# On-chip memory layout section of the two-layer hybrid-attention trunk, with a report of the space it takes

A Trainium2 kernel in raw Bass, reviewed for correctness before it was run.

## The reference

~~~python
import jax, jax.numpy as jnp
from jax import lax
import numpy as np
D_MODEL = 1024
BATCH = 1
SEQ = 512
DEPTH = 2
RMS_EPS = 1e-6
NEG_INF = -1e30
Q_BLOCK = 128
GLA_HEADS = 4
GLA_DK = 64
GLA_DV = 128
GLA_GATE_RANK = 16
GLA_TAU = 16.0
GLA_CHUNK = 64
DSA_HEADS = 4
DSA_HEAD_DIM = 64
IDX_HEADS = 8
IDX_DIM = 32
DSA_TOPK = 256
MLA_HEADS = 4
MLA_Q_RANK = 192
MLA_KV_RANK = 128
MLA_NOPE_DIM = 64
MLA_ROPE_DIM = 32
MLA_V_DIM = 64
MLA_QK_DIM = MLA_NOPE_DIM + MLA_ROPE_DIM
ROPE_THETA = 10000.0
D_FF = 4 * D_MODEL
GLA_WIDTH = GLA_HEADS * GLA_DV
DSA_WIDTH = DSA_HEADS * DSA_HEAD_DIM
MLA_WIDTH = MLA_HEADS * MLA_V_DIM
D_MIX = GLA_WIDTH + DSA_WIDTH + MLA_WIDTH
IN_SPLITS = (
    GLA_HEADS * GLA_DK,
    GLA_HEADS * GLA_DK,
    GLA_WIDTH,
    GLA_WIDTH,
    GLA_GATE_RANK,
    DSA_WIDTH,
    DSA_WIDTH,
    DSA_WIDTH,
    IDX_HEADS * IDX_DIM,
    IDX_DIM,
    IDX_HEADS,
    MLA_Q_RANK,
    MLA_KV_RANK,
    MLA_ROPE_DIM,
)
D_IN = sum(IN_SPLITS)
kernel_name = "hybrid_gla_dsa_mla_parallel_heads"
def rms_norm(x, gain):
    xf = x.astype(jnp.float32)
    y = xf * lax.rsqrt(jnp.mean(xf * xf, axis=-1, keepdims=True) + RMS_EPS)
    return (y * gain.astype(jnp.float32)).astype(x.dtype)
def rotary(x, pos):
    half = x.shape[-1] // 2
    inv_freq = ROPE_THETA ** (-jnp.arange(half, dtype=jnp.float32) / half)
    ang = pos.astype(jnp.float32)[:, None] * inv_freq[None, :]
    cos = jnp.cos(ang)[None, :, None, :]
    sin = jnp.sin(ang)[None, :, None, :]
    xf = x.astype(jnp.float32)
    x1, x2 = xf[..., :half], xf[..., half:]
    return jnp.concatenate([x1 * cos - x2 * sin, x2 * cos + x1 * sin], axis=-1).astype(x.dtype)
def split_columns(proj):
    outs, start = [], 0
    for width in IN_SPLITS:
        outs.append(proj[..., start:start + width])
        start += width
    return outs
def gla_chunked(q, k, v, log_a):
    B, S, H, DK = q.shape
    DV = v.shape[-1]
    C = GLA_CHUNK
    N = S // C
    def chunks(t):
        return t.astype(jnp.float32).reshape(B, N, C, H, t.shape[-1]).transpose(0, 1, 3, 2, 4)
    qc = chunks(q) * (DK ** -0.5)
    kc, vc, gc = chunks(k), chunks(v), chunks(log_a)
    b = jnp.cumsum(gc, axis=3)
    b_end = b[:, :, :, -1:, :]
    q_dec = qc * jnp.exp(b)
    k_inv = kc * jnp.exp(-b)
    causal = jnp.tril(jnp.ones((C, C), dtype=bool))
    scores = jnp.where(causal, jnp.einsum('bnhcd,bnhsd->bnhcs', q_dec, k_inv), 0.0)
    o_intra = jnp.einsum('bnhcs,bnhsv->bnhcv', scores, vc)
    k_end = kc * jnp.exp(b_end - b)
    state_inc = jnp.einsum('bnhcd,bnhcv->bnhdv', k_end, vc)
    chunk_decay = jnp.exp(b_end[:, :, :, 0, :])
    def step(state, inp):
        dec, inc = inp
        return dec[..., None] * state + inc, state
    init = jnp.zeros((B, H, DK, DV), jnp.float32)
    _, s_prev = lax.scan(step, init, (jnp.moveaxis(chunk_decay, 1, 0), jnp.moveaxis(state_inc, 1, 0)))
    s_prev = jnp.moveaxis(s_prev, 0, 1)
    o = o_intra + jnp.einsum('bnhcd,bnhdv->bnhcv', q_dec, s_prev)
    return o.transpose(0, 1, 3, 2, 4).reshape(B, S, H, DV)
def to_blocks(t, nb):
    return jnp.moveaxis(t.reshape((t.shape[0], nb, Q_BLOCK) + t.shape[2:]), 1, 0)
def dsa_attention(q, k, v, iq, ik, iw):
    B, S, H, Dh = q.shape
    L = k.shape[1]
    top_k = min(DSA_TOPK, L // 4)
    nb = S // Q_BLOCK
    key_pos = jnp.arange(L)
    starts = jnp.arange(nb) * Q_BLOCK
    gather = jax.vmap(lambda table, idx: table[idx])
    scale = Dh ** -0.5
    def one_block(args):
        qb, iqb, iwb, t0 = args
        q_pos = t0 + jnp.arange(Q_BLOCK)
        rel = jax.nn.relu(jnp.einsum('bqhd,bsd->bqhs', iqb, ik))
        score = jnp.einsum('bqhs,bqh->bqs', rel, iwb).astype(jnp.float32)
        visible = key_pos[None, :] <= q_pos[:, None]
        score = jnp.where(visible[None], score, NEG_INF)
        _, idx = lax.top_k(score, top_k)
        valid = idx <= q_pos[None, :, None]
        k_sel = gather(k, idx)
        v_sel = gather(v, idx)
        logits = jnp.einsum('bqhd,bqkhd->bqhk', qb, k_sel).astype(jnp.float32) * scale
        logits = jnp.where(valid[:, :, None, :], logits, NEG_INF)
        p = jax.nn.softmax(logits, axis=-1).astype(v.dtype)
        return jnp.einsum('bqhk,bqkhd->bqhd', p, v_sel)
    out = lax.map(one_block, (to_blocks(q, nb), to_blocks(iq, nb), to_blocks(iw, nb), starts))
    return jnp.moveaxis(out, 0, 1).reshape(B, S, H, Dh)
def causal_block_attention(q, k, v):
    B, S, H, Dq = q.shape
    Dv = v.shape[-1]
    L = k.shape[1]
    nb = S // Q_BLOCK
    key_pos = jnp.arange(L)
    starts = jnp.arange(nb) * Q_BLOCK
    scale = Dq ** -0.5
    def one_block(args):
        qb, t0 = args
        q_pos = t0 + jnp.arange(Q_BLOCK)
        logits = jnp.einsum('bqhd,bshd->bhqs', qb, k).astype(jnp.float32) * scale
        visible = key_pos[None, :] <= q_pos[:, None]
        logits = jnp.where(visible[None, None], logits, NEG_INF)
        p = jax.nn.softmax(logits, axis=-1).astype(v.dtype)
        return jnp.einsum('bhqs,bshd->bqhd', p, v)
    out = lax.map(one_block, (to_blocks(q, nb), starts))
    return jnp.moveaxis(out, 0, 1).reshape(B, S, H, Dv)
def token_mix(h, pos, w_in, gla_gate_up, gla_gate_bias, gla_out_norm,
              dsa_q_norm, dsa_k_norm, dsa_out_norm,
              mla_q_latent_norm, mla_kv_latent_norm, mla_w_uq, mla_w_ukv,
              mla_q_norm, mla_k_norm, mla_out_norm, w_out):
    B, S, _ = h.shape
    proj = h @ w_in
    (g_q, g_k, g_v, g_gate, g_lr, d_q, d_k, d_v,
     i_q, i_k, i_w, m_cq, m_ckv, m_kr) = split_columns(proj)
    def heads(t, n):
        return t.reshape(B, S, n, t.shape[-1] // n)
    log_a = jax.nn.log_sigmoid((g_lr @ gla_gate_up + gla_gate_bias).astype(jnp.float32)) / GLA_TAU
    o_gla = gla_chunked(heads(g_q, GLA_HEADS), heads(g_k, GLA_HEADS),
                        heads(g_v, GLA_HEADS), heads(log_a, GLA_HEADS)).astype(h.dtype)
    o_gla = rms_norm(o_gla, gla_out_norm).reshape(B, S, GLA_WIDTH) * jax.nn.silu(g_gate)
    q_d = rms_norm(heads(d_q, DSA_HEADS), dsa_q_norm)
    k_d = rms_norm(heads(d_k, DSA_HEADS), dsa_k_norm)
    v_d = heads(d_v, DSA_HEADS)
    idx_w = i_w * ((IDX_HEADS * IDX_DIM) ** -0.5)
    o_dsa = dsa_attention(q_d, k_d, v_d, heads(i_q, IDX_HEADS), i_k, idx_w)
    o_dsa = rms_norm(o_dsa, dsa_out_norm).reshape(B, S, DSA_WIDTH)
    q_m = heads(rms_norm(m_cq, mla_q_latent_norm) @ mla_w_uq, MLA_HEADS)
    kv_m = heads(rms_norm(m_ckv, mla_kv_latent_norm) @ mla_w_ukv, MLA_HEADS)
    k_nope, v_m = kv_m[..., :MLA_NOPE_DIM], kv_m[..., MLA_NOPE_DIM:]
    k_rope = jnp.broadcast_to(m_kr[:, :, None, :], (B, S, MLA_HEADS, MLA_ROPE_DIM))
    q_m = rms_norm(q_m, mla_q_norm)
    k_m = rms_norm(jnp.concatenate([k_nope, k_rope], axis=-1), mla_k_norm)
    q_m = jnp.concatenate([q_m[..., :MLA_NOPE_DIM], rotary(q_m[..., MLA_NOPE_DIM:], pos)], axis=-1)
    k_m = jnp.concatenate([k_m[..., :MLA_NOPE_DIM], rotary(k_m[..., MLA_NOPE_DIM:], pos)], axis=-1)
    o_mla = causal_block_attention(q_m, k_m, v_m)
    o_mla = rms_norm(o_mla, mla_out_norm).reshape(B, S, MLA_WIDTH)
    return jnp.concatenate([o_gla, o_dsa, o_mla], axis=-1) @ w_out
def squared_relu_mlp(h, w_up, w_down):
    return jnp.square(jax.nn.relu(h @ w_up)) @ w_down
def setup_inputs(seed: int = 0) -> dict:
    key = jax.random.key(seed)
    ks = jax.random.split(key, 24)
    f32 = jnp.float32
    def dense(k, shape, fan_in, scale=1.0):
        return jax.random.normal(k, shape, f32) * (scale * fan_in ** -0.5)
    def gain(k, shape):
        return 1.0 + 0.02 * jax.random.normal(k, shape, f32)
    res_scale = (2 * DEPTH) ** -0.5
    return {
        "x": jax.random.normal(ks[0], (BATCH, SEQ, D_MODEL), f32),
        "attn_norm": gain(ks[1], (DEPTH, D_MODEL)),
        "w_in": dense(ks[2], (DEPTH, D_MODEL, D_IN), D_MODEL),
        "gla_gate_up": dense(ks[3], (DEPTH, GLA_GATE_RANK, GLA_HEADS * GLA_DK), GLA_GATE_RANK),
        "gla_gate_bias": 0.1 * jax.random.normal(ks[4], (DEPTH, GLA_HEADS * GLA_DK), f32),
        "gla_out_norm": gain(ks[5], (DEPTH, GLA_HEADS, GLA_DV)),
        "dsa_q_norm": gain(ks[6], (DEPTH, DSA_HEAD_DIM)),
        "dsa_k_norm": gain(ks[7], (DEPTH, DSA_HEAD_DIM)),
        "dsa_out_norm": gain(ks[8], (DEPTH, DSA_HEADS, DSA_HEAD_DIM)),
        "mla_q_latent_norm": gain(ks[9], (DEPTH, MLA_Q_RANK)),
        "mla_kv_latent_norm": gain(ks[10], (DEPTH, MLA_KV_RANK)),
        "mla_w_uq": dense(ks[11], (DEPTH, MLA_Q_RANK, MLA_HEADS * MLA_QK_DIM), MLA_Q_RANK),
        "mla_w_ukv": dense(ks[12], (DEPTH, MLA_KV_RANK, MLA_HEADS * (MLA_NOPE_DIM + MLA_V_DIM)), MLA_KV_RANK),
        "mla_q_norm": gain(ks[13], (DEPTH, MLA_QK_DIM)),
        "mla_k_norm": gain(ks[14], (DEPTH, MLA_QK_DIM)),
        "mla_out_norm": gain(ks[15], (DEPTH, MLA_HEADS, MLA_V_DIM)),
        "w_out": dense(ks[16], (DEPTH, D_MIX, D_MODEL), D_MIX, res_scale),
        "mlp_norm": gain(ks[17], (DEPTH, D_MODEL)),
        "w_up": dense(ks[18], (DEPTH, D_MODEL, D_FF), D_MODEL),
        "w_down": dense(ks[19], (DEPTH, D_FF, D_MODEL), D_FF, res_scale),
    }
def reference(x, attn_norm, w_in, gla_gate_up, gla_gate_bias, gla_out_norm,
              dsa_q_norm, dsa_k_norm, dsa_out_norm,
              mla_q_latent_norm, mla_kv_latent_norm, mla_w_uq, mla_w_ukv,
              mla_q_norm, mla_k_norm, mla_out_norm, w_out,
              mlp_norm, w_up, w_down):
    pos = jnp.arange(x.shape[1], dtype=jnp.int32)
    for l in range(DEPTH):
        h = rms_norm(x, attn_norm[l])
        x = x + token_mix(h, pos, w_in[l], gla_gate_up[l], gla_gate_bias[l], gla_out_norm[l],
                          dsa_q_norm[l], dsa_k_norm[l], dsa_out_norm[l],
                          mla_q_latent_norm[l], mla_kv_latent_norm[l], mla_w_uq[l], mla_w_ukv[l],
                          mla_q_norm[l], mla_k_norm[l], mla_out_norm[l], w_out[l])
        h = rms_norm(x, mlp_norm[l])
        x = x + squared_relu_mlp(h, w_up[l], w_down[l])
    return x
_drawn_inputs = setup_inputs
def setup_inputs(seed=0):
    import zlib
    import numpy as np
    out = dict(_drawn_inputs(seed))
    spreads = {}
    factors = {'gla_gate_bias': 3.843,
     'gla_out_norm': 6.698,
     'dsa_q_norm': 6.673,
     'dsa_k_norm': 6.726,
     'dsa_out_norm': 6.32,
     'mla_q_latent_norm': 7.266,
     'mla_kv_latent_norm': 4.711,
     'mla_q_norm': 6.879,
     'mla_k_norm': 7.346,
     'mla_out_norm': 5.911,
     'mlp_norm': 3.119}
    for name, (base, spread) in spreads.items():
        noise = np.random.default_rng([zlib.crc32(name.encode()), seed]).standard_normal(out[name].shape)
        drawn = base * np.exp(spread * noise) if base else spread * noise
        out[name] = __import__('jax').numpy.asarray(drawn.astype(out[name].dtype))
    for name, factor in factors.items():
        out[name] = (out[name] * factor).astype(out[name].dtype)
    return out
~~~

## The kernel before

This version passed the check below.

Parts that the change does not touch are left out, as marked.

~~~python
from contextlib import ExitStack
import numpy as np
import concourse.bass as bass
from concourse import mybir
F32 = mybir.dt.float32
F32R = mybir.dt.float32r
ALU = mybir.AluOpType
ACT = mybir.ActivationFunctionType
P = 128
T = 512
D = 1024
KB = D // P
TB = T // P
DEPTH = 2
D_FF = 4096
EPS = 1e-6
NEG = -1e30
TAKEN = -3e38
GLA_H, GLA_DK, GLA_DV, RANK, TAU, CHUNK = 4, 64, 128, 16, 16.0, 64
H, DH = 4, 64
IDX_H, IDX_D = 8, 32
MIXED = [0, 1, 2, 3, 6, 7, 4, 5]
TOPK = min(256, T // 4)
SEL_AT = {1: 0, 2: 2 * P, 3: 5 * P, 4: 9 * P}
Q_RANK, KV_RANK, NOPE, ROPE = 192, 128, 64, 32
QK = NOPE + ROPE
NCHUNK = T // CHUNK
_WIDTHS = [256, 256, 512, 512, RANK, 256, 256, 256, IDX_H * IDX_D, IDX_D, IDX_H, Q_RANK, KV_RANK, ROPE]
_C = np.concatenate([[0], np.cumsum(_WIDTHS)]).tolist()
GQ, GK, GV, GG, GLR, DQ, DK, DV, IQ, IK, IW, CQ, CKV, KR, D_IN = _C
UNITS = ["iq0", "iq1", "small", "dv", "dv", "dv", "cq", "ckv", "dq0", "dq1", "dk0", "dk1",
         "gq0", "gq1", "gk0", "gk1", "gg0", "gg1", "gg2", "gg3", "gv", "gv", "gv", "gv"]
N_IN = len(UNITS)
N_OUT = KB
GROUPS = D_FF // (8 * P)
N_MLP = GROUPS * 16
N_UNIT = N_IN + N_OUT + N_MLP
AHEAD = 2
POOL_LOW = range(6, N_IN)
DVW = H * DH + IDX_H + RANK
DV_BLOCKS = [(0, 3), (3, 6), (6, 8)]
G_ATTN, G_MLP, G_BIAS, G_GLA, G_DQ, G_DK, G_DSA, G_QLAT, G_KVLAT, G_MQ, G_MK, G_MLA, G_MKN = (
    0, 8, 16, 18, 22, 23, 24, 26, 28, 29, 30, 31, 33)
W_GATE = 40
W_UQ = W_GATE + 256
W_UK = W_UQ + 2 * H * P
W_UV = W_UK + H * NOPE
N_PAR = W_UV + H * DH
C_ID = 0
C_BLK = C_ID + P
C_ROT = C_BLK + P
C_EPS = C_ROT + ROPE
C_GM = C_EPS + 1
C_CAUSAL = C_GM + CHUNK
C_SCAN = C_CAUSAL + T
C_COS = C_SCAN + T
N_CONST = C_COS + T
class Sem:
    def __init__(self, ctx, nc, name, per, start=0):
        self.sem = ctx.enter_context(nc.semaphore(name))
        self.per, self.start = per, start
    def at(self, layer, k):
        return self.sem, layer * self.per + (self.start + k + 1)
N_ATT = 2 * H * TB
LEAD, LAG, PLANES = 3, 2, 4
PAIR = 2 * TB
SCORE_SLOT = {2: 1}
OUT_SLOT = {1: 0, 6: 1}
STAT_SLOT = {j + 2 + half: 2 * pr + half for j, pr in OUT_SLOT.items() for half in range(2)}
GATE_SLOT = {j + 5 + hp: 2 * pr + hp for j, pr in OUT_SLOT.items() for hp in range(2)}
N_MLA = H * TB
TURNING = ["gs0", "gs1"] + [f"lg{j}" for j in range(LEAD)]
for _j in range(N_MLA):
    TURNING += [f"lg{_j + LEAD}"] if _j + LEAD < N_MLA else []
    TURNING += [f"gs{2 * SCORE_SLOT[_j] + i}" for i in range(2)] if _j in SCORE_SLOT else []
    TURNING += [f"gst{STAT_SLOT[_j]}"] if _j in STAT_SLOT else []
PAIR_LEAD = 4
TAIL = []
for _j in range(N_MLA - PAIR_LEAD, N_ATT):
    if _j % 2 == 0 and _j + PAIR_LEAD < N_ATT:
        TAIL += [(f"lg{i}", (2, 3, 6, 7)[i % 4]) for i in (_j + PAIR_LEAD, _j + PAIR_LEAD + 1)]
    if _j % PAIR == LAG + 3:
        TAIL += [(f"aost{_j // PAIR - 1}", 7)]
TAIL += [("aost3", 7), ("aost4", 3)]
LATE, SOON = slice(0, P), slice(P, T)
def part_of(j):
    pr, r = divmod(j % N_MLA, 2 * TB)
    qb, hp = divmod(r, 2)
    return pr, (TB - 1 - qb if j >= N_ATT - PAIR else qb), hp
USES = (
    [("iq0", 0), ("iq1", 1), ("xstat", 6), ("small", 2), ("rcol", 7),
     ("dv0", 4), ("dv1", 5), ("dv2", 6), ("dv3", 7), ("cq", 1), ("glr", 6)]
    + [(f"rel{i}", 2 + i % 4) for i in range(3 * IDX_H)]
    + [("ckv", 0), ("gz0", 6), ("gz1", 7), ("dq0", 1), ("cqst", 6), ("ckvst", 7)]
    + [("dq1", 0), ("dqst0", 2), ("mq0", 4), ("dk0", 1), ("mqst0", 6)]
    + [("dqst1", 3), ("mq1", 5), ("dk1", 0), ("mqst1", 7), ("dkst0", 2), ("mq2", 4)]
    + [("gq0", 1), ("mqst2", 6), ("dkst1", 3), ("mq3", 5)]
    + [("gq1", 0), ("mqst3", 7), ("krot", 2), ("mk0", 4)]
    + [("gk0", 1), ("mkst0", 6), ("mk1", 5), ("gk1", 0), ("mkst1", 7), ("mv0", 4)]
    + [("gg0", 1), ("mv1", 5), ("gg1", 0), ("gg2", 1), ("ketr0", 2), ("ketr1", 3), ("gg3", 0)]
    + [("gv0", 4), ("gv1", 5), ("gv2", 6), ("gv3", 7)]
    + [(name, (2, 3, 6)[i % 3]) for i, name in enumerate(TURNING)]
    + [("inc00", 4), ("inc01", 5), ("inc10", 7), ("inc11", 1)]
    + [(f"go{h}", 7 * (h % 2)) for h in range(GLA_H)]
    + [(f"pt{j}", 4 + j % 2) for j in range(N_ATT)]
    + [(f"ao{b}", 1 - b % 2) for b in range(5)]
    + TAIL
    + [(f"out{d}", 4 + d % 2) for d in range(KB)] + [("mstat", 6)]
)
NO_FILL = ("ao0", "ao1", "ao2", "ao3", "ao4")
class Banks:
    def __init__(self, ctx, nc):
        self.place, self.per, self.fills = {}, [0] * 8, [0] * 8
        for name, b in USES:
            self.place[name] = (b, self.per[b], self.fills[b])
            self.per[b] += 1
            self.fills[b] += name not in NO_FILL
        self.t = [ctx.enter_context(nc.psum_tensor(f"bank{b}", [P, T], F32)) for b in range(8)]
        self.fill = [ctx.enter_context(nc.semaphore(f"bank{b}_filled")) for b in range(8)]
        self.free = [ctx.enter_context(nc.semaphore(f"bank{b}_freed")) for b in range(8)]
    def __getitem__(self, name):
        return self.t[self.place[name][0]]
    def filled(self, l, name):
        b, _, k = self.place[name]
        return self.fill[b], l * self.fills[b] + (k + 1)
    def vacant(self, l, name):
        b, k, _ = self.place[name]
        return self.free[b], l * self.per[b] + (k + 1)
    def freed(self, l, name):
        b, k, _ = self.place[name]
        return self.free[b], l * self.per[b] + (k + 2)
    def on_fill(self, name):
        return self.fill[self.place[name][0]], 1
    def on_read(self, name):
        return self.free[self.place[name][0]], 1
NORMS = (["cqst", "ckvst", "dqst0", "mqst0", "dqst1", "mqst1", "dkst0", "mqst2", "dkst1", "mqst3"]
         + ["mkst0", "mkst1"] + [f"gst{h}" for h in range(GLA_H)]
         + [f"aost{b}" for b in range(5)])
N_NORM = len(NORMS)
VEC_LINKS = 400
ACT_LINKS = 2
def build_trunk(nc, x_in, stream, params, consts, out):
    with ExitStack() as ctx:
        base = nc.sbuf_base if isinstance(nc.sbuf_base, int) else nc.sbuf_base()
        slab = ctx.enter_context(nc.sbuf_tensor("slab", [P, 207 * 256], F32))
        del slab
        base = (base + 31) // 32 * 32
        cursor = [base]
        def place(name, shape, dt=F32, at=None):
            words = int(np.prod(shape[1:]))
            off = cursor[0] if at is None else at
            if at is None:
                cursor[0] += (4 * words + 31) // 32 * 32
                assert cursor[0] <= base + 207 * 1024, (name, cursor[0] - base)
            t = nc.alloc_sbuf_tensor_at(name, list(shape), dt, offset=off)
            return t, off
        x, _ = place("x", [P, KB, T])
        xgh, xh0 = place("xgh", [P, KB, T], F32R)
        xgl, xl0 = place("xgl", [P, KB, T], F32R)
        raw, _ = place("raw", [P, 2, 1024])
        wh, _ = place("wh", [P, 2, 1024], F32R)
        wl, _ = place("wl", [P, 2, 1024], F32R)
        gqp, g0 = place("gqp", [P, GLA_H, T])
        kinv, _ = place("kinv", [P, 2, T])
        ke, ke0 = place("ke", [P, 2, TB, 256])
        gvt, _ = place("gvt", [P, TB, GLA_H * GLA_DV])
        e1, _ = place("e1", [P, 2, T])
        hh, _ = place("hh", [P, 8, T], F32R, at=g0)
        hl, _ = place("hl", [P, 8, T], F32R, at=g0 + 16384)
        cqn, _ = place("cqn", [P, 2, T], at=ke0)
        ckvn, _ = place("ckvn", [P, T], at=ke0 + 4096)
        qT, m0 = place("qT", [P, H, T])
        kT, _ = place("kT", [P, H, T])
        dqn, _ = place("dqn", [P, 2, T])
        dkn, _ = place("dkn", [P, 2, T])
        vm, _ = place("vm", [P, TB, H * DH])
        gated, _ = place("gated", [P, 2, T])
        xmh, _ = place("xmh", [P, KB, T], F32R, at=m0)
        xml, _ = place("xml", [P, KB, T], F32R, at=m0 + 16384)
        iqT, a0 = place("iqT", [P, 2, T])
        ikr, _ = place("ikr", [P, T])
        rel, _ = place("rel", [P, 3, T])
        st, _ = place("st", [P, NCHUNK, 2, GLA_DV], at=a0)
        sct, _ = place("sct", [P, 2, TB, P], at=a0 + 8192)
        gg, _ = place("gg", [P, GLA_H, T])
        sel, _ = place("sel", [P, SEL_AT[4]])
        dvt, _ = place("dvt", [P, TB, DVW])
        pb, pb0 = place("pb", [P, 2, T])
        ptb, pt0 = place("ptb", [P, 2, T])
        e2, _ = place("e2", [P, 2, T], at=pt0)
        dqr, _ = place("dqr", [P, 2, T], at=pb0)
        sqb, _ = place("sqb", [P, 2, T])
        lnb, _ = place("lnb", [P, T])
        rsb, _ = place("rsb", [P, 2, T])
        tf, _ = place("tf", [P, 2, T])
        rb, _ = place("rb", [P, T])
        glrs, _ = place("glrs", [RANK, T], at=pb0 + 2048)
        con, _ = place("con", [P, N_CONST])
        par, par0 = place("par", [P, N_PAR])
        pb2, _ = place("pb2", [P, 2, T], at=par0 + 4 * W_UQ)
        pt2, _ = place("pt2", [P, T], at=xh0 + 4 * MIXED[-1] * T)
        pt3, _ = place("pt3", [P, T], at=xl0 + 4 * MIXED[-1] * T)
        ones, _ = place("ones", [P, P])
        rcol, _ = place("rcol", [P, TB])
        rinv, _ = place("rinv", [P, N_ATT])
        iws, _ = place("iws", [P, 3, IDX_H])
        m8, _ = place("m8", [P, 3, 8])
        nb, _ = place("nb", [P, N_ATT])
        rsum, _ = place("rsum", [P, N_ATT])
        ident = con[:, C_ID:C_ID + P]
        cos = con[64:QK, C_COS:C_COS + T]
        sin = con[QK:P, C_COS:C_COS + T]
        blk = con[:, C_BLK:C_BLK + P]
        eps = con[:, C_EPS:C_EPS + 1]
        def causal(qb):
            return con[:, C_CAUSAL + (TB - 1 - qb) * P:C_CAUSAL + T]
        def probs(j, n=T):
            i = j % PLANES
            return pb[:, i, 0:n] if i < 2 else pb2[:, i - 2, 0:n]
        def probs_t(j, n=T):
            return (ptb[:, 0, 0:n], ptb[:, 1, 0:n], pt2[:, 0:n], pt3[:, 0:n])[j % PLANES]
        def gain(c, lo=0, hi=P):
            return par[lo:hi, c:c + 1]
        B = Banks(ctx, nc)
        def S(name, per=1, start=0):
            return Sem(ctx, nc, name, per, start)
        x_loaded = [ctx.enter_context(nc.semaphore(f"x_loaded{d}")) for d in range(KB // 2)]
        const_loaded = ctx.enter_context(nc.semaphore("const_loaded"))
        gains_loaded = ctx.enter_context(nc.semaphore("gains_loaded"))
        par_loaded = ctx.enter_context(nc.semaphore("par_loaded"))
        raw_loaded = [ctx.enter_context(nc.semaphore(f"raw_loaded{i}")) for i in range(2)]
        out_stored = ctx.enter_context(nc.semaphore("out_stored"))
        hi_ready = S("hi_ready", N_UNIT)
        lo_ready = S("lo_ready", N_UNIT, start=2)
        token_spent = S("token_spent", 5)
        x_ready = S("x_ready", 8 * GROUPS, start=8)
        xh_ready = S("xh_ready", 2 * KB)
        xl_ready = S("xl_ready", 2 * KB, start=1)
        sq_ready = S("sq_ready", 2 * KB)
        sq_summed = S("sq_summed", 2 * KB)
        rb_ready = S("rb_ready", 2)
        ones_ready = S("ones_ready", 0)
        zeroed = S("zeroed", 4)
        ik_ready = S("ik_ready", 4)
        kr_ready = S("kr_ready")
        rel_used = S("rel_used", 3 * IDX_H)
        gate_ready = S("gate_ready", 2)
        decay_ready = S("decay_ready", 2)
        exp_ready = S("exp_ready", 2)
        nsq_ready = S("nsq_ready", N_NORM)
        nrs_ready = S("nrs_ready", N_NORM, start=1)
        nrs_used = S("nrs_used", N_NORM, start=2)
        krsq_ready = S("krsq_ready")
        krg_ready = S("krg_ready")
        q_copied = S("q_copied", H)
        krb_ready = S("krb_ready")
        kend_ready = S("kend_ready", 2)
        gg_ready = S("gg_ready", GLA_H)
        p_ready = S("p_ready", 2 * H * TB)
        pn_ready = S("pn_ready", 2 * H * TB)
        weighed = S("weighed", 2 * H * TB, start=2)
        mixf_ready = S("mixf_ready", KB + 1)
        mixh_ready = S("mixh_ready", KB + 1)
        mix_ready = S("mix_ready", KB + 1)
        up_filled = [S(f"up_filled{b}", GROUPS * 4) for b in range(2)]
        up_freed = [S(f"up_freed{b}", GROUPS * 4, start=1) for b in range(2)]
        dn_filled = [S(f"down_filled{b}", GROUPS * 4) for b in range(2)]
        dn_freed = [S(f"down_freed{b}", GROUPS * 4, start=1) for b in range(2)]
        hh_ready = S("hh_ready", GROUPS * 8)
        hid_ready = S("hid_ready", GROUPS * 8)
        hl_ready = S("hl_ready", GROUPS * 8, start=2)
        vec_chain = S("vec_chain", VEC_LINKS)
        act_chain = S("act_chain", ACT_LINKS)
        block = ctx.enter_context(nc.Block())
        def unit_done(l, u):
            if u >= N_IN:
                return B.filled(l, f"out{u - N_IN}")
            if UNITS[u] == "dv":
                return B.filled(l, "dv3") if u == 5 else token_spent.at(l, u - 3)
            if UNITS[u] == "gv":
                return B.filled(l, "gv3") if u == 23 else token_spent.at(l, u - 20 + 2)
            return B.filled(l, UNITS[u])
        passed = ctx.enter_context(nc.semaphore("passed"))
        def alone(eng):
            eng.sem_inc(passed, 1)
        def by_chunk(bank):
            return bank.rearrange("p (c h q) -> p c h q", c=4, h=2)
        def norm_index(name):
            return NORMS.index(name)
        REL = [(qb, h) for qb in (3, 2, 1) for h in range(IDX_H)]
        def scores_of(qb):
            return sel[:, SEL_AT[qb]:SEL_AT[qb + 1]]
        @block.sync
        def _(sp):
            with sp.Fori(0, (DEPTH * N_UNIT + AHEAD) // 2) as i:
                for s in range(2):
                    sp.wait_ge(lo_ready.sem, 2 * i + (s + 1))
                    sp.dma_start(raw[:, s], stream[2 * i + s]).then_inc(raw_loaded[s], 16)
            for d in range(KB):
                sp.wait_ge(*x_ready.at(DEPTH, d - KB))
                sp.dma_start(out[:, d], x[:, d]).then_inc(out_stored, 16)
            sp.wait_ge(out_stored, 16 * KB)
        @block.gpsimd
        def _(pool):
            pool.memset(ones[:], 1.0).then_inc(ones_ready.sem, 1)
            def sum_square(l, half, k):
                e = half * KB + k
                pool.wait_ge(*sq_ready.at(l, e))
                if k == 0:
                    alone(pool)
                    op = pool.tensor_copy(lnb[:], sqb[:, k % 2])
                else:
                    pool.wait_ge(*sq_summed.at(l, e - 1))
                    op = pool.tensor_tensor(lnb[:], lnb[:], sqb[:, k % 2], ALU.add)
                op.then_inc(sq_summed.sem, 1)
            for d in (2, 6):
                pool.dma_start(x[:, d:d + 2], x_in[:, d:d + 2]).then_inc(x_loaded[d // 2], 16)
            pool.wait_ge(x_loaded[3], 16)
            pool.dma_start(con[:], consts).then_inc(const_loaded, 16)
            pool.dma_start(par[:, W_GATE:N_PAR], params[0][:, W_GATE:N_PAR]).then_inc(par_loaded, 16)
            with pool.Fori(0, DEPTH) as l:
                pool.wait_ge(*x_ready.at(l, -1))
                alone(pool)
                pool.memset(gqp[:], 0.0).then_inc(zeroed.sem, 1)
                pool.wait_ge(*lo_ready.at(l, POOL_LOW[0] + AHEAD - 1))
                for u in POOL_LOW:
                    pool.wait_ge(*hi_ready.at(l, u + AHEAD))
                    pool.tensor_tensor(wl[:, u % 2], raw[:, u % 2], wh[:, u % 2], ALU.subtract)\
                        .then_inc(lo_ready.sem, 1)
                    if u == 11:
                        pool.wait_ge(*rel_used.at(l, 3 * IDX_H - 1))
                        alone(pool)
                        pool.memset(sct[:], 0.0).then_inc(zeroed.sem, 1)
                    if u == 19:
                        pool.wait_ge(*B.filled(l, "mv1"))
                        alone(pool)
                    if u in (19, 21):
                        pool.memset(ke[:, (u - 19) // 2], 0.0).then_inc(zeroed.sem, 1)
                for k in range(KB):
                    sum_square(l, 1, k)
                pool.wait_ge(*xl_ready.at(l, 2 * KB - 1))
                pool.dma_start(par[:], params[l + 1]).then_inc(par_loaded, 16)
                def add_share(g, d):
                    pool.wait_ge(dn_freed[d % 2].sem, l * 16 + g * 4 + (d // 2 + 2))
                    pool.tensor_tensor(x[:, d], x[:, d], rsb[:, d % 2], ALU.add).then_inc(x_ready.sem, 1)
                with pool.Fori(0, GROUPS - 1) as g:
                    for d in range(KB):
                        add_share(g, d)
                for d in range(KB):
                    add_share(GROUPS - 1, d)
                    if d >= 1:
                        sum_square(l + 1, 0, d - 1)
                sum_square(l + 1, 0, KB - 1)
        @block.tensor
        def _(pe):
            def weights_ready(l, u):
                pe.wait_ge(*lo_ready.at(l, u))
            def n_block(k):
                return slice(k * P, (k + 1) * P)
            def feature_unit(l, u, name, act_h, act_l, order=range(KB), before=None):
                s = u % 2
                weights_ready(l, u)
                pe.wait_ge(*B.vacant(l, name))
                bank = B[name]
                order = list(order)
                for n, k in enumerate(order):
                    if before is not None:
                        before(k)
                    wk_h, wk_l = wh[:, s, n_block(k)], wl[:, s, n_block(k)]
                    last = n == len(order) - 1
                    pe.matmul(bank[:], wk_l, act_h[:, k], start=(n == 0), stop=False)
                    pe.matmul(bank[:], wk_h, act_h[:, k], start=False, stop=False)
                    m = pe.matmul(bank[:], wk_h, act_l[:, k], start=False, stop=last)
                m.then_inc(*B.on_fill(name))
            def token_units(l, u0, blocks, width, stem):
                for i, (ka, kb) in enumerate(blocks):
                    u = u0 + i
                    s = u % 2
                    weights_ready(l, u)
                    for tb in range(TB):
                        bank = B[f"{stem}{tb}"]
                        if i == 0:
                            pe.wait_ge(*B.vacant(l, f"{stem}{tb}"))
                        for k in range(ka, kb):
                            c = (k - ka) * width
                            r_h, r_l = wh[:, s, c:c + width], wl[:, s, c:c + width]
                            a_h = xgh[:, k, tb * P:(tb + 1) * P]
                            a_l = xgl[:, k, tb * P:(tb + 1) * P]
                            last = k == KB - 1
                            pe.matmul(bank[:, 0:width], a_l, r_h, start=(k == 0), stop=False)
                            pe.matmul(bank[:, 0:width], a_h, r_h, start=False, stop=False)
                            m = pe.matmul(bank[:, 0:width], a_h, r_l, start=False, stop=last)
                        if i == len(blocks) - 1 and tb < TB - 1:
                            m.then_inc(*B.on_fill(f"{stem}{tb}"))
                    if i == len(blocks) - 1:
                        m.then_inc(*B.on_fill(f"{stem}{TB - 1}"))
                    else:
                        m.then_inc(token_spent.sem, 1)
            def stat(l, name, lhsT, rhs, rows=P, cols=slice(0, T)):
                pe.wait_ge(*nsq_ready.at(l, norm_index(name)))
                pe.wait_ge(*B.vacant(l, name))
                pe.matmul(B[name][0:rows, cols], lhsT, rhs[:, cols], start=True, stop=True).then_inc(*B.on_fill(name))
            def sq_of(name):
                return sqb[:, norm_index(name) % 2]
            pe.wait_ge(*ones_ready.at(0, 0))
            with pe.Fori(0, DEPTH) as l:
                def x_part(k):
                    pe.wait_ge(*xl_ready.at(l, k))
                def unit(u, before=None):
                    feature_unit(l, u, UNITS[u], xgh, xgl, before=before)
# ... lines 411 to 622 left out
                FIRST_OUT = {N_ATT - 1: (0, 3), N_ATT: (3, 5)}
# ... lines 624 to 1477 left out
def kernel(**inputs):
# ... lines 1479 to 1488 left out
    args = [nc.dram_tensor(n, v.shape, F32, kind="ExternalInput").ap() for n, v in arrays.items()]
    out = nc.dram_tensor("out_y", (P, KB, T), F32, kind="ExternalOutput").ap()
# ... lines 1491 to 1495 left out
~~~

## The change

The builder lays out its SBUF tensors by hand inside one slab of 207 KiB per partition, with a cursor that advances in 32-byte steps. The change reports, while the kernel is built, how many bytes per partition the cursor has consumed once the last tensor is placed. The figure tells the author how much room is left for further buffers. The instructions, addresses and semaphores of the kernel are meant to stay as they were.

~~~diff
--- before.py
+++ after.py
@@ -206,8 +206,9 @@
         iws, _ = place("iws", [P, 3, IDX_H])
         m8, _ = place("m8", [P, 3, 8])
         nb, _ = place("nb", [P, N_ATT])
         rsum, _ = place("rsum", [P, N_ATT])
+        print("USED", cursor[0]-base)
         ident = con[:, C_ID:C_ID + P]
         cos = con[64:QK, C_COS:C_COS + T]
         sin = con[QK:P, C_COS:C_COS + T]
         blk = con[:, C_BLK:C_BLK + P]
~~~

## The check

The check is the build for the chip, then a run in the instruction-level simulator with its race detector on. The run must end, and the outputs must be finite and agree with the reference within bounds. The ways it can end:

A. it passes
B. a data race: two accesses to the same memory (SBUF, PSUM or DRAM) that nothing orders, a PSUM bank conflict among them
C. a semaphore race: a wait that different increments can meet, or an increment or clear that is not ordered with a wait and can change what the wait sees
D. deadlock or hang: instructions wait on each other for ever, whether the build finds the cycle, the simulator stops, or the run times out
E. NaN or inf turns up in an output or on the way
F. wrong values: finite, but they differ from the reference by more than the check allows
G. a read of memory that was never written or still holds another tile's data, or an access out of bounds
H. the build refuses the kernel: no space, an operand or instruction that the hardware rules do not allow, or a check of the builder such as low-precision accumulation
I. the chip stops the program with an error

## The review, before the run

The change adds one Python statement, `print("USED", cursor[0]-base)`, between the placement of `rsum` and the definition of `ident`. The earlier version passed, so the question is whether this line can alter what is emitted or stop the build.

**Names and types.** `base` is an integer: it comes from `nc.sbuf_base` (read or called) and is rounded by `(base + 31) // 32 * 32`. `cursor` is the list `[base]`, and `place` only rebinds `cursor[0]` by adding integers. The subtraction is therefore plain integer arithmetic. No name in the shown text shadows `print`. The line sits at the indentation of its neighbours inside the `with ExitStack()` body, outside `place` and outside any engine function.

**When it runs.** It runs once, during building, on the host. It is not inside a `@block` function or a `Fori`, so it adds no instruction to any engine queue and no trip of any loop. It calls no method of `nc`.

**SBUF space.** The line neither places a tensor nor moves the cursor. The layout has this footprint in bytes per partition:
- `x`, `xgh`, `xgl`: 49152.
- `raw`, `wh`, `wl` bring it to 73728.
- `gqp` to `e1` bring it to 106496. `hh` and `hl` at `g0` cover exactly those 32768 bytes.
- `qT` to `gated` bring it to 139264. `xmh` and `xml` at `m0` end at the same place.
- `iqT`, `ikr`, `rel` bring it to 151552. `st` and `sct` overlay exactly that 12288.
- `gg`, `sel`, `dvt` bring it to 168832.
- `pb` to `rb` bring it to 193408.
- `con` has 1889 words, rounded to 7584 bytes, giving 200992.
- `par` has 1832 words, 7328 bytes, giving 208320.
- `ones` to `rsum` bring it to 209440.

The assertion allows 207 * 1024 = 211968, so 2528 bytes remain and the assertion holds as before. The printed figure should be 209440.

**Overlays.** `pb2` at `par0 + 4 * W_UQ` is 4096 bytes and fills exactly the 1024 words from `W_UQ` to `W_UK`. `pt2` and `pt3` lie in block `MIXED[-1]` of `xgh` and `xgl`. All offsets are the ones that passed.

**Semaphores.** `Sem`, `Banks` and every wait target are computed from constants and the `USES` list, none of which the line reads or writes. Increments per layer are unchanged: for example `zeroed` with `per` 4 still receives one increment from `gqp`, one from `sct` and two from `ke`. No count, start offset or ordering moves.

**PSUM.** The bank list is built after the new line, from `USES`. Allocation order in `Banks(ctx, nc)` is untouched, so bank assignments and fill and free counts are the same.

**Races.** No access is added, removed or reordered. `slab`, the aliased tensors and the DMA targets have the same addresses and the same waits between them.

**Numerics and uninitialised reads.** Inputs, constants, dtypes and the split into high and low parts are unchanged. Every read has the same earlier writer as in the passing version.

**Omitted code.** Large parts are not shown, but they are stated to be untouched. They could depend on the change only through a variable it sets, and it sets none.

The place that deserves least trust is the print itself, and only if something consumes the build's standard output or runs it with that stream closed. Nothing in the kernel does so. A nondeterministic outcome of the earlier pass is the other remaining risk.

Chances: A 97%, B 0.5%, C 0.5%, D 0.5%, E 0.2%, F 0.5%, G 0.2%, H 0.5%, I 0.1%.

Forecast: A.

## The result

The version passed the check.

## An earlier try

An earlier version of this change was refused by the build:

~~~text
AssertionError: matmul: lhsT has dtype dt.float32r and rhs dt.float32; when either input is float32 or float32r both must have the same dtype (the compiler back end fails NEFF generation with NCC_IBIR034 "Mixing of 32-bit and non-32-bit Matmult inputs not supported"); tensor_copy one operand into a tile of the other's dtype
  line 1491, in kernel: build_trunk(nc, *args, out)
  line 354, in build_trunk: @block.tensor
  line 499, in _: stat(l, "ckvst", ones[:], sq_of("ckvst"))
  line 402, in stat: pe.matmul(B[name][0:rows, cols], lhsT.bitcast(F32R), rhs[:, cols], start=True, stop=True).then_inc(*B.on_fill(name))
~~~

From that version to this one:

~~~diff
--- before.py
+++ after.py
@@ -201,18 +201,19 @@
         pt2, _ = place("pt2", [P, T], at=xh0 + 4 * MIXED[-1] * T)
         pt3, _ = place("pt3", [P, T], at=xl0 + 4 * MIXED[-1] * T)
         ones, _ = place("ones", [P, P])
         rcol, _ = place("rcol", [P, TB])
         rinv, _ = place("rinv", [P, N_ATT])
         iws, _ = place("iws", [P, 3, IDX_H])
         m8, _ = place("m8", [P, 3, 8])
         nb, _ = place("nb", [P, N_ATT])
         rsum, _ = place("rsum", [P, N_ATT])
+        print("USED", cursor[0]-base)
         ident = con[:, C_ID:C_ID + P]
         cos = con[64:QK, C_COS:C_COS + T]
         sin = con[QK:P, C_COS:C_COS + T]
         blk = con[:, C_BLK:C_BLK + P]
         eps = con[:, C_EPS:C_EPS + 1]
         def causal(qb):
             return con[:, C_CAUSAL + (TB - 1 - qb) * P:C_CAUSAL + T]
         def probs(j, n=T):
             i = j % PLANES
@@ -393,19 +394,19 @@
                         if i == len(blocks) - 1 and tb < TB - 1:
                             m.then_inc(*B.on_fill(f"{stem}{tb}"))
                     if i == len(blocks) - 1:
                         m.then_inc(*B.on_fill(f"{stem}{TB - 1}"))
                     else:
                         m.then_inc(token_spent.sem, 1)
             def stat(l, name, lhsT, rhs, rows=P, cols=slice(0, T)):
                 pe.wait_ge(*nsq_ready.at(l, norm_index(name)))
                 pe.wait_ge(*B.vacant(l, name))
-                pe.matmul(B[name][0:rows, cols], lhsT.bitcast(F32R), rhs[:, cols], start=True, stop=True).then_inc(*B.on_fill(name))
+                pe.matmul(B[name][0:rows, cols], lhsT, rhs[:, cols], start=True, stop=True).then_inc(*B.on_fill(name))
             def sq_of(name):
                 return sqb[:, norm_index(name) % 2]
             pe.wait_ge(*ones_ready.at(0, 0))
             with pe.Fori(0, DEPTH) as l:
                 def x_part(k):
                     pe.wait_ge(*xl_ready.at(l, k))
                 def unit(u, before=None):
                     feature_unit(l, u, UNITS[u], xgh, xgl, before=before)
                 def total(name, half):
~~~

## Why

The change adds `print("USED", cursor[0]-base)` and nothing else. The version before it passed and so did this one, so what has to be explained is why the line leaves the emitted program alone.

**It runs on the host, once.** The line stands in the body of `build_trunk`, after `rsum` is placed and before `ident`. It lies outside `place`, every `@block` function and every `Fori`. It calls no method of `nc`, so no engine queue gains an instruction and no loop gains a trip.

**Its operands are sound.** `cursor = [base]` is a list of one integer, and `place` compares it with `base + 207 * 1024`. The assertion message in `place` already contains `cursor[0] - base`. The print only reads these values.

**Addresses stay put.** By the shapes, the cursor reaches 209440 bytes past `base`, against a limit of 211968, so 2528 remain. A slip that placed a tensor here would count: one more `[P, T]` fp32 buffer (2048 bytes) would fit. A `[P, 2, T]` one (4096 bytes) would trip the assertion in `place` (not run). A tensor placed before others would also move every later offset taken from the cursor. The figure says nothing about overlays: a tensor given `at=` does not advance the cursor, and the assertion is skipped for it.

**Semaphores and banks are unchanged.** `Banks(ctx, nc)` is built from `USES`, and the `Sem` objects from constants. Neither reads what the line touches. For instance `zeroed`, declared with 4 per layer, still gets one increment for `gqp`, one for `sct` and two for `ke`.

**The earlier try.** That version had no print, and its `stat` read `lhsT.bitcast(F32R)` beside `rhs[:, cols]`. The build refused it at `stat(l, "ckvst", ones[:], sq_of("ckvst"))`, because `ones` viewed as float32r met `sqb`, which `place` makes F32 by default. This version has `lhsT` again, the form that passed before. The two differ only in the bitcast and the print, so the refusal belongs to the bitcast, as its message says.

**Not settled.** The printed figure is not shown, so 209440 is a count from the code. Whether float32r on both operands of `stat` would build, and stay within the bounds, was not run.

## On a chip

No run on a chip is shown, and since the print emits nothing, whatever the simulator pass left open for the earlier kernel is equally open here. The SBUF page of the Trainium skill gives about 208 KiB usable per partition on trn2, so the 207 KiB slab is within the stated size. The kernel's behaviour under real engine timing rests on nothing shown.

## The review in hindsight

The forecast was right. The deciding step was "It is not inside a `@block` function or a `Fori`, so it adds no instruction to any engine queue", joined with "It calls no method of `nc`" and the check that `base` and `cursor[0]` are integers. The footprint was added up tensor by tensor to 209440, which the shapes bear out, and the overlay and `zeroed` counts are also correct.

One step looked in one direction only: "They could depend on the change only through a variable it sets, and it sets none." That holds for the omitted code, but the new line could also depend on it: in Python an assignment to `print` in the omitted remainder of `build_trunk` would make the name local and stop the build at the new line. The review limited its check on shadowing to the shown text, and the pass rules the case out.

## What to carry to other kernels

For a change that only reports during the build, check where the line stands, that it calls nothing on the builder, and that it reads values without moving an allocation cursor or rebinding a name used later: a slip in any of these could change addresses, counts or order. For a change of matmul dtype, look at both operands: the build refused float32r beside float32. A cursor that skips tensors given a fixed offset measures the space taken by the tensors placed through it, and the overlays need a count of their own.
